# A change to a kernel

A Trainium2 kernel in raw Bass. Each change is traced through the code before it is run; then its result is given, and at the end why.

## The inputs

From the reference program:

~~~python
D_MODEL = 1024
BATCH = 1
SEQ = 1024
DEPTH = 2
DEC_BATCH = 8
DEC_SEQ = 16
PAST_LEN = 1024
CHUNK = 64
A_HEADS = 8
A_KV_HEADS = 2
A_GROUP = A_HEADS // A_KV_HEADS
HEAD_DIM = 64
A_Q = A_HEADS * HEAD_DIM
A_KV = A_KV_HEADS * HEAD_DIM
WINDOW = 128
WIN_CHUNKS = WINDOW // CHUNK
ROPE_DIM = HEAD_DIM // 4
ROPE_THETA = 500000.0
CONV_CH = D_MODEL // 2
CONV_W = 31
M_HEADS = 4
M_WIDTH = D_MODEL
M_DIM = M_WIDTH // M_HEADS
QK_CONV_W = 4
D_FF = 4 * D_MODEL
EVEN_IN = A_Q + 2 * A_KV + 2 * CONV_CH
EVEN_MIX = A_Q + CONV_CH
ODD_IN = 4 * M_WIDTH + 2 * M_HEADS
N_EVEN = (DEPTH + 1) // 2
N_ODD = DEPTH // 2
EPS = 1e-6
kernel_name = 'hybrid_streaming_swa_conformer_mlstm_step'
~~~

The reference program's inputs, by name, type and shape:

~~~text
x_prompt: float32 [1, 1024, 1024]
x_sample: float32 [8, 16, 1024]
cache_swa_k: float32 [1, 8, 128, 2, 64]
cache_swa_v: float32 [1, 8, 128, 2, 64]
state_conv: float32 [1, 8, 30, 512]
state_qk_conv: float32 [1, 8, 3, 2048]
state_mlstm_C: float32 [1, 8, 4, 256, 256]
state_mlstm_n: float32 [1, 8, 4, 256]
state_mlstm_m: float32 [1, 8, 4]
norm_mix_g: float32 [2, 1024]
norm_ffn_g: float32 [2, 1024]
norm_out_g: float32 [1024]
w_in_even: float32 [1, 1024, 1792]
attn_sink: float32 [1, 8]
conv_w: float32 [1, 31, 512]
conv_b: float32 [1, 512]
conv_ln_g: float32 [1, 512]
conv_ln_b: float32 [1, 512]
w_out_even: float32 [1, 1024, 1024]
w_in_odd: float32 [1, 1024, 4104]
qk_conv_w: float32 [1, 4, 2048]
qk_conv_b: float32 [1, 2048]
gate_b_i: float32 [1, 4]
gate_b_f: float32 [1, 4]
mlstm_norm_g: float32 [1, 1024]
w_out_odd: float32 [1, 1024, 1024]
w_ff1: float32 [2, 1024, 4096]
w_ff2: float32 [2, 4096, 1024]
~~~

## The kernel

This version passes the check below. Parts that the changes do not touch are left out, as marked.

~~~python
import concourse.bass as bass
from concourse import mybir
from contextlib import ExitStack
F32 = mybir.dt.float32
F32R = mybir.dt.float32r
ALU = mybir.AluOpType
ACT = mybir.ActivationFunctionType
AX = mybir.AxisListType.X
P = 128
D = 1024
KT = D // P
TP = 1024
NB, TB = 8, 16
T = TP + NB * TB
NT = 3
TN = T // NT
EPS = 1e-6
# ... lines 18 to 27 left out
SLOT_IN = [2, 4, 3, 5]
# ... lines 29 to 34 left out
MD = 256
# ... lines 36 to 68 left out
NCOL = C_MH + MH * 16
K_ID, K_ONE, K_PERM, K_CAUS, K_BLK = range(5)
NK = 5
H_W, H_B, H_G, H_SEL = 0, 16, 20, 22
NH = H_SEL + P
# ... lines 74 to 87 left out
def build(nc, t):
    es = ExitStack()
    with es:
        def sb(name, shape, dt=F32):
            return es.enter_context(nc.sbuf_tensor(name, shape, dt))
        def sem(name):
            return es.enter_context(nc.semaphore(name))
        cols = sb("cols", [P, NCOL])
        mats = sb("mats", [P, NK, P])
        head_par = sb("head_par", [P, NH])
        w_raw = sb("w_raw", [P, 2, D])
        w_hi = sb("w_hi", [P, 2, D], F32R)
        w_lo = sb("w_lo", [P, 2, D], F32R)
        a_hi = sb("a_hi", [P, KT, T], F32R)
        with nc.sbuf_tensor("a_lo", [P, KT, T], F32R) as a_lo:
# ... lines 103 to 108 stand in the diff
            pass
        high = sb("high", [P, HIGH])
        psum = es.enter_context(nc.psum_tensor("psum", [P, 8, 512], F32))
        ident = mats[:, K_ID, :]
        ones = mats[:, K_ONE, :]
        x = low[:, 0:KT * T].rearrange("p (k t) -> p k t", k=KT)
        def carve(buf):
# ... lines 116 to 123 left out
                    v = v.rearrange("p (a b) -> p a b", a=shape[0])
                if len(shape) == 3:
                    v = v.rearrange("p (a b c) -> p a b c", a=shape[0], b=shape[1])
                return v
# ... lines 128 to 133 stand in the diff
        ext = take(CT + 2, EXT)
        vT = take(T)
        take = carve(high)
        qT = take(4, T)
# ... lines 138 to 141 left out
        cos, sin, za, zs = take(T), take(T), take(T), take(T)
# ... lines 143 to 153 left out
        lnsq = low[:, 4 * EXT:4 * EXT + CT * TN].rearrange("p (a b) -> p a b", a=CT)
        take = carve(low)
        mq, mk, mo, mv = take(2, T), take(2, T), take(2, T), take(2, T)
        ks = take(MD)
        take = carve(high)
        vaug = take(NLC + 1, MA)
        qext = take(2, QEXT)
# ... lines 161 to 167 stand in the diff
        mix = take(2, T)
        mneg = take(T)
        rows = mix[:, 0, :]
        eM = take(2, P)
        sT = take(2, P)
        tB = take(2, MA + 1)
# ... lines 174 to 180 stand in the diff
        wcb = take(MH, 16)
        wch = take(16)
        mend = take(16)
        ws8 = take(NB)
        sm = take(2, 8)
        wd = take(MH * 16)
        junk = take(MD)
        Q_INT, Q_WS, Q_G, Q_EM = range(4)
        cols_in, mats_in, cs_tab_in, cache_in, hist_in = [sem(n) for n in (
# ... lines 190 to 206 stand in the diff
                "hi", "mixed")]
        spilled, gates_act, gate_rows, g_out = sem("spilled"), sem("gates_act"), sem("gate_rows"), sem("gate_out")
        par_in, head_set, qconv, qsilu, osig, vtr, vcp = [sem("m_" + n) for n in (
            "par_in", "head_set", "conv", "silu", "ogate", "vtr", "vcopied")]
        qh_in = [sem(f"m_hist_in{i}") for i in range(4)]
        qh_out = [sem(f"m_hist_out{i}") for i in range(4)]
        es_done, e_done, st_done, intra_done, kw_done, ab_done, tb_done, num_done, c_done, cu_done, dn_done, ss_done, \
            sc_own, sc_done, hn_done, ht_done, mix_done = [sem("m_" + n) for n in (
                "scores", "decay", "gated", "intra", "kw", "numer", "inter_scaled", "num", "delta", "state", "den",
# ... lines 216 to 236 stand in the diff
            d = (p_ - p + k) // 2
            if isinstance(c, int) and not 0 <= 2 * (c - d) + p_ < UNITS:
                return None
# ... lines 240 to 260 left out
        def out3(b):
            s = 3 * (b % 2)
            return psum[:, s:s + 3, 0:TN]
        def by3(v):
            return v.rearrange("p (a b) -> p a b", a=NT)
        def gain(m, k):
            return cols[:, C_G + KT * m + k:C_G + KT * m + k + 1]
        def tok(i):
            return slice(i * TN, (i + 1) * TN)
# ... lines 270 to 272 left out
        def _(sp):
            def load(u, s, split):
                if split is not None:
                    sp.wait_ge(w_split, split)
                sp.dma_start(w_raw[:, s, :], t["wall"][u]).then_inc(w_in[s], 16)
# ... lines 278 to 283 left out
        @block.gpsimd
        def _(pool):
            def split(s, loads, units, used):
# ... lines 287 to 293 stand in the diff
                nc.gpsimd.tensor_tensor(w_lo[:, s, :], w_raw[:, s, :], w_hi[:, s, :].bitcast(F32), ALU.subtract)\
                    .then_inc(w_split, 1)
            def single(u, used):
# ... lines 297 to 304 left out
            product_s = kwm[:, 0, 0:NB * TB]
            def tap(n):
                j, r = POOL_TAPS[n]
                src, dst = ext[:, SLOT_IN[j], :], ext[:, j, :]
                sdst = sample(dst[:, TP:T], 0, TB)
                ssrc = src[:, HIST + TP:EXT].rearrange("p (b w) -> p b w", w=HIST + TB)[:, :, r:r + TB]
                w = cols[:, C_CW + CW * j + r:C_CW + CW * j + r + 1]
                if n == 0:
                    pool.wait_ge(cols_in, 16)
                    pool.wait_ge(pads, 1)
                    pool.wait_ge(hist_in, 16 * CT)
                    pool.wait_ge(ext_done, j + 1)
                    cb = cols[:, C_CB + j:C_CB + j + 1]
                    nc.gpsimd.tensor_scalar(dst[:, 0:TP], src[:, 0:TP], w, cb, ALU.mult, ALU.add)\
                        .then_inc(pool_conv, 1)
                    nc.gpsimd.tensor_scalar(sdst, ssrc, w, cb, ALU.mult, ALU.add).then_inc(pool_conv, 1)
                    return
                if n == CW:
                    pool.wait_ge(conv_done, 2 * (DVE_TAPS[3] + T3))
                m = 4 * n - 2
                parts = [(dst[:, 0:TP], src[:, r:r + TP], product_p),
# ... lines 326 to 329 left out
                for q, (o, _, z) in enumerate(parts):
                    pool.wait_ge(pool_conv, m + q + 1)
                    nc.gpsimd.tensor_tensor(o, o, z, ALU.add).then_inc(pool_conv, 1)
# ... lines 333 to 342 left out
            pool.dma_start(vc[:, :, :], t["vcache"]).then_inc(vc_in, 16)
# ... lines 344 to 386 left out
        def _(pe):
            mm = nc.tensor.matmul
            tr = nc.tensor.transpose
            def passes(s, k, kk, b, hi, lo, first, last):
                z = 3 * (b % 2)
                n = 0
                for w, a in ((w_hi, hi), (w_hi, lo), (w_lo, hi)):
                    for i in range(NT):
                        r = mm(psum[:, z + i, 0:TN], w[:, s, k * P:(k + 1) * P], a[:, kk, tok(i)],
# ... lines 396 to 398 left out
            def unit(s, units, b, free, ready=None):
                pe.wait_ge(w_split, units)
                if free is not None:
                    pe.wait_ge(evicted, free)
                for k in range(KT):
                    if ready is not None:
                        ready(k)
                    r = passes(s, k, k, b, a_hi, a_lo, k == 0, k == KT - 1)
                r.then_inc(block_done, 1)
            def aux(n, cells, done=True):
                if n >= 2:
                    pe.wait_ge(aux_read, n - 1)
                bank = 6 + n % 2
                for c in cells:
                    if len(c) == 3:
                        lo_, hi_, (a, b_, st_, sp_) = c
                        r = mm(psum[:, bank, lo_:hi_], a, b_, start=st_, stop=sp_)
                    else:
                        rows_, lo_, hi_, a = c
                        r = tr(psum[0:rows_, bank, lo_:hi_], a, ident)
# ... lines 419 to 426 stand in the diff
                        token_sums(*sums)
                    pe.wait_ge(lo_done, base + k + 1)
# ... lines 429 to 434 stand in the diff
                        unit(u % 2, 8 * c + (u + 1), b, 12 * c + (b - 1))
                    for j in range(4):
                        u = u0 + FK + j
                        pe.wait_ge(w_split, 8 * c + (u + 1))
# ... lines 439 to 446 left out
                with pe.Fori(0, FC - 1) as c:
                    chunk(c)
                    unit(u0 % 2, 8 * c + (u0 + 9), b0, 12 * c + (b0 + 11))
                chunk(FC - 1)
# ... lines 451 to 457 stand in the diff
            def rope(n, b, src):
                pe.wait_ge(evicted, b + 1)
                for i in range(NT):
                    aux(n + i, [(0, TN, (mats[:, K_PERM, :], src[:, tok(i)], True, True))])
            unit(0, 11, 10, 9)
            rope(AX_KROPE, 8, kT)
            pe.wait_ge(evicted, 10)
            for g in range(4):
                aux(AX_V + g, [(P, P * i, P * i + P, vT[:, CH * (4 * g + i):CH * (4 * g + i) + P]) for i in range(4)])
            for g in range(2):
                aux(AX_V + 4 + g, [(TB, P * i, P * i + P, vT[:, TP + TB * (4 * g + i):TP + TB * (4 * g + i + 1)])
                                   for i in range(4)])
            for j in range(1, 4):
                unit((10 + j) % 2, 11 + j, 10 + j, 9 + j)
                rope(AX_QROPE + NT * (j - 1), 9 + j, qT[:, j - 1, :])
            rope(AX_QROPE + NT * 3, 13, qT[:, 3, :])
# ... lines 474 to 477 left out
            def scores(c, p):
# ... lines 479 to 481 left out
                if is_sample(c):
# ... lines 483 to 485 left out
                    pe.wait_ge(kc_done, 1)
# ... lines 487 to 496 left out
            def flip(c, p):
# ... lines 498 to 503 left out
                pe.sem_inc(pe_step, 1)
# ... lines 505 to 513 left out
            def weigh(c, p):
# ... lines 515 to 520 left out
                pe.sem_inc(pe_step, 1)
# ... lines 522 to 534 left out
            def flip_out(c, p):
                pe.wait_ge(o_done, 2 * c + p + 1)
                tr(psum[:, 6 + p, P:2 * P], (obs if is_sample(c) else ob)[:, p, :], ident).then_inc(ot_done, 1)
            def layer_norm(n):
                if n == 2 * NCH + 1:
                    pe.wait_ge(conv_done, 2 * (DVE_TAPS[3] + T3))
                    pe.wait_ge(pool_conv, POOL_STEPS)
                    pe.wait_ge(ptb_done, 2 * NCH - 4)
                for g in {1: (0, 1), 3: (2,), 5: (3,), 6: (4,), 7: (5,)}.get(n - 2 * NCH, ()):
                    i = g % NT
                    if g >= 2:
                        pe.wait_ge(ln_read, g - 1)
                    if g >= NT:
                        pe.wait_ge(ln_sq, i + 1)
                    for j in range(CT):
                        r = mm(psum[:, 3 + 2 * (g % 2), 0:TN], ones, ext[:, j, tok(i)] if g < NT else lnsq[:, j, :],
# ... lines 551 to 560 left out
            pe.wait_ge(aux_read, AX_R1)
            attention_steps(pe, step)
            pe.wait_ge(mixed, 2 * NCH + NB)
            pe.wait_ge(ln_read, 2 * NT)
            def normed_conv(k):
                if k == CT:
                    pe.wait_ge(ln_lo, NT)
            for j in range(2):
                unit(j, U_OUT0 + j + 1, j, B_OUT0 + j - 1, None if j else normed_conv)
            with pe.Fori(1, 4) as i:
                for s in range(2):
# ... lines 572 to 577 stand in the diff
            for g in range(3):
                aux(AX_GT + g, [(P, P * i, P * i + P, rows[:, P * (4 * g + i):P * (4 * g + i + 1)])
                                for i in range(min(4, NLC + 1 - 4 * g))])
            pe.wait_ge(gate_rows, GATE_ROWS)
            aux(AX_WC, [(0, MH * 16, (ones[0:MH, :], wd[0:MH, :], True, True))])
            pe.wait_ge(aux_read, AX_R3)
            def head(h, last):
                def turn(n, src):
                    if n >= 2:
                        pe.wait_ge(vcp, 10 * h + (n - 1))
                    for j in range(2):
                        r = tr(psum[:, 6 + n % 2, P * j:P * j + P], src(j), ident)
                    r.then_inc(vtr, 1)
                for j in range(2, 6):
                    b = B_HEAD + j
                    if j > 2:
                        unit((U_HEAD + j) % 2, 8 * h + (U_HEAD + j + 1), b, 8 * h + (b - 1))
# ... lines 595 to 601 left out
                unit((U_HEAD + 6) % 2, 8 * h + (U_HEAD + 7), b, 8 * h + (b - 1))
# ... lines 603 to 605 left out
                def piece(m):
# ... lines 607 to 610 left out
                    if i == 0:
                        pe.wait_ge(w_split, 8 * h + (U_HEAD + j + 1))
# ... lines 613 to 616 left out
                    for k in range(KT):
                        for q, (w, a) in enumerate(((w_hi, a_hi), (w_hi, a_lo), (w_lo, a_hi))):
                            r = mm(psum[:, PIECE_BANK, 0:TN], w[:, s, k * P:(k + 1) * P], a[:, k, tok(i)],
# ... lines 620 to 643 left out
                def stream(b, c, first):
# ... lines 645 to 651 left out
                    pe.wait_ge(kwm_done, 8 * h + (b + 1))
                    if first:
                        pe.wait_ge(cu_done, 9 * h + (c + 2))
                    else:
                        pe.wait_ge(csu_done, 8 * h + (b + ONE))
# ... lines 657 to 659 left out
                    r.then_inc(csc_done, 1)
# ... lines 661 to 670 left out
                pe.wait_ge(qx_done, h + 1)
                pe.wait_ge(evicted, 8 * h + (B_HEAD + 7))
                for p in range(NLC + 1):
# ... lines 674 to 679 left out
                    if c < NLC:
# ... lines 681 to 687 left out
                        if c >= 1:
                            pe.wait_ge(csu_done, 8 * h + (min(c + (c == NLC - 1), NB) + ONE))
# ... lines 690 to 699 left out
                if not last:
                    pe.wait_ge(mix_done, 9 * h + (9 + ONE))
                    pe.wait_ge(csu_done, 8 * h + (8 + ONE))
                    b = B_HEAD + 10
                    unit((U_HEAD + 2) % 2, 8 * h + (U_HEAD + 11), b, 8 * h + (b - 1))
# ... lines 705 to 708 left out
            pe.wait_ge(csu_done, 8 * MH + ONE)
            for j in range(8):
                u, b = U_OUT1 + j, B_OUT1 + j
# ... lines 712 to 717 stand in the diff
            for counted in [h_done, mix_done, csu_done, mix_out, cp_out] + cs_out + qh_out:
                dve.sem_inc(counted, ONE)
            def rest(m, k, n, src=None, g=None):
                dve.wait_ge(hi_done, n)
# ... lines 722 to 725 left out
            def add_squares(m, k):
                n = KT * m + k
                dve.wait_ge(sq_done, n + 1)
                q = (sq, hid)[k % 2]
                if k == 0:
                    V.tensor_copy(ssq[:, :], q).then_inc(ssq_done, 1)
                else:
# ... lines 733 to 745 stand in the diff
            def residual(b, count, k, x_ready=None):
                dve.wait_ge(block_done, count)
                if x_ready is not None:
                    dve.wait_ge(x_in[k], x_ready)
                V.tensor_tensor(by3(x[:, k, :]), out3(b), by3(x[:, k, :]), ALU.add).then_inc(evicted, 1)
            def ff(b0, m, last):
                hb = FK * FC * (b0 > B_GATE)
                def up(c, j):
                    dve.wait_ge(block_done, 12 * c + (b0 + j + 1))
                    dve.wait_ge(h_done, FK * c + (hb + j + ONE))
                    V.scalar_tensor_tensor(out=by3(hid), in0=out3(b0 + j), scalar=0.0, in1=by3(rbc[:, :]),
# ... lines 757 to 776 left out
            V.memset(ext[:, 2:CT + 2, 0:HIST], 0.0).then_inc(pads, 1)
            token_scale(AX_R0, 0)
            def glu(j):
                project(2 * j, za)
                project(2 * j + 1, zs)
                dve.wait_ge(sig_done, j + 1)
                e = ext[:, SLOT_IN[j], :]
                V.tensor_tensor(e[:, HIST:HIST + TP], za[:, 0:TP], zs[:, 0:TP], ALU.mult)
                V.tensor_tensor(sample(e[:, HIST + TP:EXT], HIST, HIST + TB), sample(za[:, TP:T], 0, TB),
                                sample(zs[:, TP:T], 0, TB), ALU.mult).then_inc(ext_done, 1)
            def conv(j, first, last):
                src, dst = ext[:, SLOT_IN[j], :], ext[:, j, :]
# ... lines 789 to 791 left out
                if first == 0:
                    w = cols[:, C_CW + CW * j:C_CW + CW * j + 1]
                    cb = cols[:, C_CB + j:C_CB + j + 1]
                    dve.wait_ge(ext_done, j + 1)
                    dve.wait_ge(pads, 1)
                    dve.wait_ge(hist_in, 16 * CT)
                    if j > 0:
                        dve.wait_ge(conv_done, n)
                        dve.wait_ge(conv_out[SLOT_IN.index(j)], 32)
                    V.tensor_scalar(dst[:, 0:TP], src[:, 0:TP], w, cb, ALU.mult, ALU.add).then_inc(conv_done, 1)
                    V.tensor_scalar(sdst, ssrc[:, :, 0:TB], w, cb, ALU.mult, ALU.add).then_inc(conv_done, 1)
                    first = 1
                with dve.Fori(first, last) as r:
                    w = cols[:, bass.ds(r + (C_CW + CW * j), 1)]
                    dve.wait_ge(conv_done, 2 * r + (n - 1))
                    V.scalar_tensor_tensor(out=dst[:, 0:TP], in0=src[:, bass.ds(r, TP)], scalar=w,
                                           in1=dst[:, 0:TP], op0=ALU.mult, op1=ALU.add).then_inc(conv_done, 1)
                    dve.wait_ge(conv_done, 2 * r + n)
                    V.scalar_tensor_tensor(out=sdst, in0=ssrc[:, :, bass.ds(r, TB)], scalar=w,
                                           in1=sdst, op0=ALU.mult, op1=ALU.add).then_inc(conv_done, 1)
            def rope(n, dst, tile):
                for i in range(NT):
                    dve.wait_ge(aux_done, n + i + 1)
                    V.tensor_tensor(za[:, tok(i)], psum[:, 6 + (n + i) % 2, 0:TN], sin[:, tok(i)], ALU.mult)\
                        .then_inc(aux_read, 1)
                    V.tensor_tensor(dst[:, tok(i)], dst[:, tok(i)], cos[:, tok(i)], ALU.mult).then_inc(rope_done, 1)
                    dve.wait_ge(aux_read, n + i + 1)
                    dve.wait_ge(rope_done, 2 * (NT * tile + i) + 1)
                    V.tensor_tensor(dst[:, tok(i)], dst[:, tok(i)], za[:, tok(i)], ALU.add).then_inc(rope_done, 1)
# ... lines 821 to 833 left out
            project(10, qT[:, 0, :])
            dve.wait_ge(cs_tab_in, 32)
            rope(AX_KROPE, kT, 0)
# ... lines 837 to 843 stand in the diff
            conv(2, 29, CW)
            conv(3, 0, 7)
            project(11, qT[:, 1, :])
            rope(AX_QROPE, qT[:, 0, :], 1)
            conv(3, 7, 10)
            project(12, qT[:, 2, :])
            rope(AX_QROPE + NT, qT[:, 1, :], 2)
            conv(3, 10, T3)
            project(13, qT[:, 3, :])
            rope(AX_QROPE + 2 * NT, qT[:, 2, :], 3)
            rope(AX_QROPE + 3 * NT, qT[:, 3, :], 4)
            rows_v = zs[:, :]
            def centre(i):
                dve.wait_ge(ln_sum, i + 1)
                for j in range(CT):
                    r = V.scalar_tensor_tensor(out=ext[:, j, tok(i)], in0=psum[:, 3 + 2 * (i % 2), 0:TN],
                                               scalar=-1.0 / (CT * P), in1=ext[:, j, tok(i)],
                                               op0=ALU.mult, op1=ALU.add)
                r.then_inc(ln_read, 1)
            def variance(i):
                n = NT + i
                dve.wait_ge(ln_sum, n + 1)
                V.tensor_scalar(rows_v[:, tok(i)], psum[:, 3 + 2 * (n % 2), 0:TN], 1.0 / (CT * P), EPS,
                                ALU.mult, ALU.add).then_inc(ln_read, 1)
                dve.wait_ge(ln_read, n + 1)
                V.reciprocal(rows_v[:, tok(i)], rows_v[:, tok(i)]).then_inc(ln_v, 1)
            def scaled(i):
                dve.wait_ge(ln_rstd, i + 1)
                V.tensor_tensor(ext[:, 0:CT, tok(i)], ext[:, 0:CT, tok(i)],
                                rows_v[:, tok(i)].unsqueeze(1).to_broadcast([P, CT, TN]), ALU.mult)\
                    .then_inc(ln_scaled, 1)
            def conv_split(i):
                dve.wait_ge(ln_y, CT * (i + 1))
                V.tensor_scalar(a_hi[:, CT:2 * CT, tok(i)], ext[:, 0:CT, tok(i)], 1.0, None, ALU.mult)\
                    .then_inc(ln_hi, 1)
                dve.wait_ge(ln_hi, i + 1)
                V.tensor_tensor(a_lo[:, CT:2 * CT, tok(i)], ext[:, 0:CT, tok(i)],
                                a_hi[:, CT:2 * CT, tok(i)].bitcast(F32), ALU.subtract).then_inc(ln_lo, 1)
# ... lines 882 to 905 left out
            def denominators(c, p):
# ... lines 907 to 913 left out
                V.reciprocal(st[:, p, 12:12 + width], st[:, p, 8:8 + width]).then_inc(den_done, 1)
# ... lines 915 to 956 left out
            dve.wait_ge(rope_done, 2 * NT * 5)
            V.memset(qs[:, :, :, :], 0.0).then_inc(stat_done, 1)
            V.memset(obs[:, :, :], 0.0)
            V.tensor_scalar(nsink, cols[:, C_SINK:C_SINK + 5], -1.0, None, ALU.mult).then_inc(stat_done, 1)
# ... lines 961 to 995 left out
            V.tensor_tensor(by3(gz)[0:64], gsrc[0:64], by3(rbc[:, :])[0:64], ALU.mult).then_inc(evicted, 1)
# ... lines 997 to 1035 left out
            for g in range(3):
                dve.wait_ge(aux_done, AX_GT + g + 1)
                k = min(4, NLC + 1 - 4 * g)
                V.tensor_copy(rtc[:, 4 * g:4 * g + k, :, :],
                              psum[:, 6 + (AX_GT + g) % 2, 0:P * k].rearrange("p (c q r) -> p c q r", c=k, q=4)[:, :, :, 0:MH])\
                    .then_inc(aux_read, 1)
            dve.wait_ge(aux_done, AX_WC + 1)
            V.tensor_copy(wcb[:, :, :], psum[:, 6 + AX_WC % 2, 0:MH * 16].rearrange("p (h i) -> p h i", h=MH))\
                .then_inc(aux_read, 1)
            dve.wait_ge(aux_read, AX_WC + 1)
# ... lines 1046 to 1049 left out
            def head(h, last):
# ... lines 1051 to 1058 left out
                dve.wait_ge(cp_out, 16 * h + ONE)
                V.memset(cst[:, :, :], 0.0).then_inc(cu_done, 1)
                def qk_ext(j):
# ... lines 1062 to 1069 left out
                    V.tensor_tensor(sample(e[:, QH + TP:QEXT], QH, QH + TB), sample(z[:, 2, TP - 2 * TN:TN], 0, TB),
                                    sample(rbc[:, TP:T], 0, TB), ALU.mult).then_inc(evicted, 1)
# ... lines 1072 to 1074 left out
                    dst = mk[:, i, :] if i < 2 else mq[:, i - 2, :]
# ... lines 1076 to 1093 left out
                r.then_inc(qx_done, 1)
                dve.wait_ge(block_done, 8 * h + (B_HEAD + 7))
                V.tensor_tensor(by3(mo[:, 0, :]), out3(B_HEAD + 6), by3(rbc[:, :]), ALU.mult).then_inc(evicted, 1)
                dve.wait_ge(mix_out, 16 * h + ONE)
                def piece(m):
# ... lines 1099 to 1107 left out
                    dst = mo[:, 1, tok(i)] if j == 7 else mv[:, j - 8, tok(i)]
# ... lines 1109 to 1117 left out
                def numerator(p):
# ... lines 1119 to 1121 left out
                    V.tensor_tensor(num[:, s, 0:MA], psum[:, 2, 0:MA], tB[:, s, 0:MA], ALU.add).then_inc(num_done, 1)
# ... lines 1123 to 1130 left out
                    V.reciprocal(sm[:, s, 2:3], sm[:, s, 1:2]).then_inc(dn_done, 1)
# ... lines 1132 to 1136 left out
                def gate_out(p):
# ... lines 1138 to 1140 left out
                    dve.wait_ge(osig, 4 * h + (LC * c // TN + 2))
# ... lines 1142 to 1146 left out
                def updated(b):
                    s = b % NCS
                    dve.wait_ge(csc_done, 8 * h + (b + 1))
                    m = csl[:, s, :].rearrange("p (k e) -> p k e", k=2)
                    V.scalar_tensor_tensor(out=m, in0=m, scalar=wch[:, 8 + b:9 + b], in1=psum[:, 4:6, 0:MA],
                                           op0=ALU.mult, op1=ALU.add).then_inc(csu_done, 1)
                gated(0)
                for p in range(NLC + 1):
# ... lines 1155 to 1158 left out
                    if c < NLC:
                        dve.wait_ge(c_done, 8 * h + (c + 1))
                        V.scalar_tensor_tensor(out=cst[:, :, :], in0=cst[:, :, :], scalar=wch[:, c:c + 1],
                                               in1=psum[:, 4:6, 0:MA], op0=ALU.mult, op1=ALU.add).then_inc(cu_done, 1)
# ... lines 1163 to 1185 left out
            token_scale(AX_R3, 3)
            ff(B_FF1, 4, True)
            token_scale(AX_R4, 4)
            for k in range(KT):
                V.scalar_tensor_tensor(out=x[:, k, :], in0=x[:, k, :], scalar=gain(4, k), in1=rbc[:, :],
                                       op0=ALU.mult, op1=ALU.mult).then_inc(y_done, 1)
        @block.scalar
        def _(act):
            A = nc.scalar.activation
            dma = act.dma_start
            def high_part(m, k, src=None):
                src = x[:, k, :] if src is None else src
                A(a_hi[:, k, :], src, ACT.Copy, scale=1.0 if m is None else gain(m, k)).then_inc(hi_done, 1)
            def square(m, k):
                n = KT * m + k
                if n >= 2:
                    act.wait_ge(ssq_done, n - 1)
# ... lines 1203 to 1209 stand in the diff
                    act.wait_ge(evicted, 12 * c + (b0 + j + 1))
                    A(h_hi[:, j, :], hid, ACT.Square)
                    A(hid, hid, ACT.Square).then_inc(hsq_done, 1)
                with act.Fori(0, FC) as c:
# ... lines 1214 to 1222 left out
            dma(cols[:, :], t["cols"]).then_inc(cols_in, 16)
            dma(mats[:, :, :], t["mats"]).then_inc(mats_in, 16)
            for k in range(KT):
                dma(x[:, k, :], t["x"][k]).then_inc(x_in[k], 16)
            dma(kc[:, :, 0:WIN], t["kcache"]).then_inc(cache_in, 16)
# ... lines 1228 to 1231 left out
                square(0, k)
            act.wait_ge(lo_done, KT)
            act.wait_ge(sq_done, KT)
            for j in range(CT):
# ... lines 1236 to 1242 stand in the diff
                act.wait_ge(evicted, 2 * j + 2)
                A(zs, zs, ACT.Sigmoid).then_inc(sig_done, 1)
                act.wait_ge(ext_done, j + 1)
                e = ext[:, SLOT_IN[j], :]
# ... lines 1247 to 1251 left out
            dma(t["v_p"], vT[:, TP - WIN:TP]).then_inc(kv_out, 16)
            dma(t["v_s"], vT[:, TP:T]).then_inc(kv_out, 16)
            act.wait_ge(kc_done, 1)
            dma(t["k_p"], kT[:, TP - WIN:TP]).then_inc(kv_out, 16)
            dma(t["k_s"], kc[:, :, TB:SK]).then_inc(kv_out, 16)
            def probs(c, p):
# ... lines 1258 to 1267 left out
                for v, a, w in cells:
                    A(pr[:, p, a:a + w], psum[:, p, a:a + w], ACT.Exp, bias=st[:, p, 2 + v:3 + v], scale=ATT_SCALE,
                      accum_out=st[:, p, 6 + v:7 + v])
                col = C_SINK + (4 if is_sample(c) else 2 * p)
                for v, _, _ in cells:
                    r = A(st[:, p, 10 + v:11 + v], cols[:, col + v:col + v + 1], ACT.Exp, bias=st[:, p, 2 + v:3 + v])
                r.then_inc(p_done, 1)
            def copy_first(c, p):
# ... lines 1276 to 1279 left out
                if is_sample(c):
                    A(pT[:, p, 0, :], psum[:, 2 + 2 * p, 0:P], ACT.Copy)
                    r = A(pT[0:TB, p, 1, :], psum[0:TB, 2 + 2 * p, P:2 * P], ACT.Copy)
# ... lines 1283 to 1286 left out
            def result_high(c, p):
                n = 2 * c + p
                act.wait_ge(ot_done, n + 1)
                act.sem_inc(act_step, 1)
# ... lines 1291 to 1293 left out
            def step(c, p):
# ... lines 1295 to 1299 left out
                if 0 <= i < NT:
# ... lines 1301 to 1304 left out
                    if i > 0:
                        act.wait_ge(ln_sum, NT + i)
                    A(lnsq[:, :, :], ext[:, 0:CT, tok(i)], ACT.Square).then_inc(ln_sq, 1)
            attention_steps(act, step)
            for i in range(NT):
                act.wait_ge(ln_v, i + 1)
                A(zs[:, tok(i)], zs[:, tok(i)], ACT.Sqrt).then_inc(ln_rstd, 1)
            for i in range(NT):
                act.wait_ge(ln_scaled, i + 1)
                for j in range(CT):
                    A(ext[:, j, tok(i)], ext[:, j, tok(i)], ACT.Silu, bias=cols[:, C_LB + j:C_LB + j + 1],
                      scale=cols[:, C_LG + j:C_LG + j + 1]).then_inc(ln_y, 1)
            act.wait_ge(ln_lo, NT)
            act.wait_ge(kv_out, 16 * 4)
# ... lines 1319 to 1335 left out
            A(gz[32:36, :], gt[32:36, :], ACT.Abs).then_inc(gact_own, 1)
            act.wait_ge(gact_own, 1)
            A(gz[32:36, :], gz[32:36, :], ACT.Exp, scale=-1.0).then_inc(gact_own, 1)
            act.wait_ge(gact_own, 2)
            A(gz[32:36, :], gz[32:36, :], ACT.Ln, bias=1.0).then_inc(gates_act, 1)
# ... lines 1341 to 1345 left out
            A(wc16[0:MH, :], wc16[0:MH, :], ACT.Exp).then_inc(gates_act, 1)
            dma(t["m_out"], mend[0:MH, :]).then_inc(g_out, 16)
            act.wait_ge(gate_rows, GATE_ROWS + 2)
            def head(h, last):
                act.wait_ge(mix_done, 9 * h + ONE)
                dma(head_par[:, :], t["head_par"][h]).then_inc(par_in, 16)
                def history(i):
                    e = qext[:, i % 2, QH + TP:QEXT].rearrange("p (b w) -> p b w", w=QH + TB)
                    dma(e[:, :, 0:QH], t["qk_hist"][h, i]).then_inc(qh_in[i], 16)
                def sample_in(b):
                    s = b % NCS
                    act.wait_ge(cs_out[s], 16 * CS_USES * h + (16 * (b // NCS) + ONE))
                    dma(csl[:, s, :], t["mem_in"][h, b]).then_inc(cs_in[s], 16)
# ... lines 1359 to 1364 left out
                def turned(n, dst):
                    act.wait_ge(vtr, 10 * h + (n + 1))
                    A(dst, psum[:, 6 + n % 2, 0:MD], ACT.Copy).then_inc(vcp, 1)
                for i in range(4):
# ... lines 1369 to 1380 left out
                    dst = mk[:, i, :] if i < 2 else mq[:, i - 2, :]
                    A(dst, dst, ACT.Silu).then_inc(qsilu, 1)
# ... lines 1383 to 1386 left out
                A(mo[:, 0, :], mo[:, 0, :], ACT.Sigmoid).then_inc(osig, 1)
                act.wait_ge(head_set, 2 * h + 2)
                def decay(p):
                    s = p % 2
                    act.wait_ge(es_done, 9 * h + (p + 1))
                    A(eM[:, s, :], psum[:, s, 0:P], ACT.Exp, bias=rth[:, SEQ[p], Q_G:Q_G + 1]).then_inc(e_done, 1)
# ... lines 1393 to 1409 left out
                def masked_keys(b):
                    if b >= 2:
                        act.wait_ge(csc_done, 8 * h + (b - 1))
                    A(kwm[:, b % 2, :], ks, ACT.Copy, scale=ws8[:, b:b + 1]).then_inc(kwm_done, 1)
                def sample_out(b):
                    s = b % NCS
                    act.wait_ge(csu_done, 8 * h + (b + 1 + ONE))
                    dma(t["mem_s"][h, b], csl[:, s, :]).then_inc(cs_out[s], 16)
                def ogate(m):
# ... lines 1419 to 1422 left out
                    A(mo[:, 1, tok(m)], mo[:, 1, tok(m)], ACT.Sigmoid).then_inc(osig, 1)
# ... lines 1424 to 1426 left out
                for p in range(NLC + 1):
# ... lines 1428 to 1444 left out
                    if last and LAST_O <= p < LAST_O + MH - 1:
                        act.wait_ge(block_done, B_OUT1)
                        act.wait_ge(mix_out, 16 * (MH - 1) + ONE)
# ... lines 1448 to 1454 left out
                dma(t["mem_p"][h], cst[:, :, :]).then_inc(cp_out, 16)
                act.wait_ge(mix_done, 9 * h + (9 + ONE))
                if not last:
                    dma(t["mix_spill"][h], mix[:, :, :]).then_inc(mix_out, 16)
# ... lines 1459 to 1469 left out
            act.wait_ge(cp_out, 16 * MH + ONE)
# ... lines 1471 to 1482 left out
            for k in range(KT):
                act.wait_ge(y_done, k + 1)
                dma(t["y"][k], x[:, k, :]).then_inc(y_out, 16)
# ... lines 1486 to 1493 stand in the diff
    "qk_s": (MH, 4, P, NB, QH), "mem_p": (MH, P, 2, MA), "mem_s": (MH, NB, P, 2 * MA), "m_out": (MH, 16),
    "x_spill": (KT, P, T), "mix_spill": (MH, P, 2, T),
}
def _lay_out(i):
# ... lines 1498 to 1504 left out
    x = np.concatenate([i["x_prompt"][0], i["x_sample"].reshape(NB * TB, D)])
# ... lines 1506 to 1508 left out
    glu = w[:, 768:].reshape(D, 2, CT, P).transpose(0, 2, 1, 3).reshape(D, 2 * half)
    q = w[:, :512].reshape(D, 2, 4, HD).transpose(0, 2, 1, 3).reshape(D, 512)
    wo = i["w_out_even"][0]
    wo = np.concatenate([wo[:512].reshape(2, 4, HD, D).transpose(1, 0, 2, 3).reshape(512, D), wo[512:]])
# ... lines 1513 to 1519 left out
    gates = np.zeros((D, P), w.dtype)
    gates[:, 0:MH] = w[:, 4 * D:4 * D + MH]
    gates[:, 32:32 + MH] = w[:, 4 * D + MH:]
    heads = w[:, :4 * D].reshape(D, 4, MH, MD)[:, [2, 1, 0, 3]].transpose(0, 2, 1, 3).reshape(D, 4 * D)
    units += [by_k(gates), by_k(heads), by_k(i["w_out_odd"][0]), ffn(1)]
    a["wall"] = np.concatenate(units)
# ... lines 1526 to 1561 left out
    cos, sin = np.ones((P, T), np.float32), np.zeros((P, T), np.float32)
# ... lines 1563 to 1626 left out
~~~

## The check

Each version is built for the chip and then run in the instruction-level simulator with its race detector on. The run must end, and the outputs must be finite and agree with the reference within bounds. A version can fail by a data race, a semaphore race, a deadlock, NaN or inf, wrong values, a read of memory that it has not written, or a refusal by the build. The simulator fills memory that was never written with NaN and refuses most reads of bytes that still belong to an earlier tile.

## Change 1, to the kernel above

~~~diff
--- before.py
+++ after.py
@@ -103,6 +103,7 @@
             pass
         back = sb("back", [P, KT, T])
         low = sb("low", [P, LOW])
+        rms = sb("rms", [P, T // P])
         rbc = sb("rbc", [P, T])
         mid = sb("mid", [P, 6784])
         with nc.sbuf_tensor("h_hi", [P, FK, T], F32R) as h_hi, nc.sbuf_tensor("h_lo", [P, FK, T], F32R) as h_lo:
@@ -128,6 +129,7 @@
             return take
         take = carve(mid)
         ssq = take(T)
+        diag = ssq
         sq = take(T)
         hid = take(T)
         take = carve(low)
@@ -161,7 +163,7 @@
         qx = take(2, NB, P)
         cst = take(2, MA)
         csl = take(NCS, 2 * MA)
-        high_end = sb("kwm", [P, 2, MD])
+        kwm = sb("kwm", [P, 2, MD])
         take = carve(high)
         gz, gt, glf, gb, gg, gd, gm, gp = [take(T) for _ in range(8)]
         take = carve(mid)
@@ -174,7 +176,6 @@
         num = take(2, MA + 1)
         kw = take(2, MD)
         hn = take(2, MD)
-        kwm = high_end
         rtc = take(NLC + 1, 4, MH)
         rth = take(NLC + 1, 4)
         wc16 = take(16)
@@ -190,17 +191,18 @@
             "cols_in", "mats_in", "cos_sin_in", "cache_in", "hist_in")]
         x_in = [sem(f"x_in{k}") for k in range(KT)]
         w_in = [sem(f"w_in{s}") for s in range(2)]
-        w_taken, w_high, w_split = sem("w_taken"), sem("w_high"), sem("w_split")
+        split_step, w_high, w_split = sem("split_step"), sem("w_high"), sem("w_split")
         block_done, evicted = sem("block_done"), sem("evicted")
-        sq_done, ssq_copy, ssq_done = sem("sq_done"), sem("ssq_copy"), sem("ssq_done")
-        aux_done, aux_read, rsum_done, rbc_done = [sem(n) for n in ("aux_done", "aux_read", "rsum_done", "rbc_done")]
+        sq_done, ssq_done = sem("sq_done"), sem("ssq_done")
+        aux_done, aux_read, rsum_done, rbc_done, diag_done = [sem(n) for n in (
+            "aux_done", "aux_read", "token_inverse", "token_root", "diag_done")]
         hi_done, lo_done, hsq_done, h_done = [sem(n) for n in ("hi_done", "lo_done", "hsq_done", "h_done")]
-        pads, sig_done, ext_done, conv_done, rope_done, v_in_place, kc_done, kv_out = [sem(n) for n in (
-            "pads", "sig_done", "ext_done", "conv_done", "rope_done", "v_in_place", "kc_done", "kv_out")]
+        pads, sig_done, ext_done, conv_done, rope_done, kc_done, kv_out = [sem(n) for n in (
+            "pads", "sig_done", "ext_done", "conv_done", "rope_done", "kc_done", "kv_out")]
         conv_out = [sem(f"conv_state_out{j}") for j in range(CT)]
         pool_conv, ln_sum, ln_read = sem("pool_conv"), sem("ln_sum"), sem("ln_read")
-        ln_centred, ln_sq, ln_v, ln_rstd, ln_scaled, ln_y, ln_hi, ln_lo = [sem("ln_" + n) for n in (
-            "centred", "sq", "var", "rstd", "scaled", "y", "hi", "lo")]
+        ln_sq, ln_v, ln_rstd, ln_scaled, ln_y, ln_hi, ln_lo = [sem("ln_" + n) for n in (
+            "sq", "var", "rstd", "scaled", "y", "hi", "lo")]
         q_staged, s_done, stat_done, m_done, p_done, t_done, pt_done, ptb_done, pe_step, pv_done, den_done, o_done, ot_done, \
             ahi_done, mixed = [sem("att_" + n) for n in (
                 "staged", "scores", "stat", "max", "probs", "tr", "tr_copied", "tr_last_copied", "step", "pv", "den", "out", "out_tr",
@@ -216,21 +218,21 @@
                 "ss", "pow", "scale", "hn", "hT", "mix")]
         cs_in = [sem(f"m_cs_in{s}") for s in range(NCS)]
         cs_out = [sem(f"m_cs_out{s}") for s in range(NCS)]
-        qx_done, kwm_done, csc_done, csu_done, cp_out, mix_out, mix_in = [sem("m_" + n) for n in (
-            "qx", "kwm", "sample_delta", "sample_state", "prompt_out", "mix_out", "mix_in")]
+        qx_done, kwm_done, csc_done, csu_done, cp_out, mix_out = [sem("m_" + n) for n in (
+            "qx", "kwm", "sample_delta", "sample_state", "prompt_out", "mix_out")]
         gact_own = sem("gates_act_own")
         vc_in, v_old_out, act_step = sem("cached_values_in"), sem("v_old_out"), sem("act_step")
         piece_done, piece_out = sem("piece_done"), sem("piece_out")
         mix_back = [sem(f"mix_back{h}") for h in range(MH)]
         y_done, y_out = sem("y_done"), sem("y_out")
         block = es.enter_context(nc.Block())
-        AX_R0, AX_KROPE, AX_V, AX_QROPE = 0, 3, 6, 12
+        AX_R0, AX_KROPE, AX_V, AX_QROPE = 0, 4, 7, 13
         AX_R1 = AX_QROPE + 4 * NT
-        AX_R2 = AX_R1 + NT
-        AX_GT = AX_R2 + NT
+        AX_R2 = AX_R1 + NT + 1
+        AX_GT = AX_R2 + NT + 1
         AX_WC = AX_GT + 3
         AX_R3 = AX_WC + 1
-        AX_R4 = AX_R3 + NT
+        AX_R4 = AX_R3 + NT + 1
         UNITS = 2 * NCH + NB
         def earlier(c, p, k):
             p_ = (p - k) % 2
@@ -287,7 +289,7 @@
                 pool.wait_ge(w_in[s], loads * 16)
                 if used is not None:
                     pool.wait_ge(block_done, used)
-                pool.sem_inc(w_taken, 1)
+                pool.sem_inc(split_step, 1)
                 nc.gpsimd.tensor_scalar(w_hi[:, s, :], w_raw[:, s, :], 1.0, 1.0, ALU.mult, ALU.mult)\
                     .then_inc(w_high, 1)
                 pool.wait_ge(w_high, units)
@@ -419,8 +421,11 @@
                 r.then_inc(aux_done, 1)
             def token_sums(n, m):
                 pe.wait_ge(ssq_done, KT * (m + 1))
+                aux(n, [(i, i + 1, (ssq[:, P * i:P * (i + 1)], ones[:, 0:1], True, True)) for i in range(T // P)])
+            def spread(n, m):
+                pe.wait_ge(diag_done, m + 1)
                 for i in range(NT):
-                    aux(n + i, [(0, TN, (ones, ssq[:, tok(i)], True, True))])
+                    aux(n + 1 + i, [(0, TN, (ones, diag[:, tok(i)], True, True))])
             def split_ready(base, sums=None):
                 def ready(k):
                     if sums and k == KT - 2:
@@ -429,6 +434,7 @@
                 return ready
             def ff(u0, b0, base, sums):
                 unit(u0 % 2, u0 + 1, b0, b0 - 1, split_ready(base, sums))
+                spread(*sums)
                 def chunk(c):
                     for j in range(1, FK):
                         u, b = u0 + j, b0 + j
@@ -451,7 +457,7 @@
             pe.wait_ge(mats_in, 16)
             unit(0, 1, 0, None, split_ready(0))
             token_sums(AX_R0, 0)
-            unit(1, 2, 1, None)
+            unit(1, 2, 1, None, lambda k: spread(AX_R0, 0) if k == 3 else None)
             with pe.Fori(1, 5) as i:
                 for s in range(2):
                     unit(s, 2 * i + (s + 1), s, 2 * i + (s - 1))
@@ -572,6 +578,7 @@
                     unit(s, 2 * i + (U_OUT0 + s + 1), s, 2 * i + (B_OUT0 + s - 1))
             ff(U_FF0, B_FF0, KT, (AX_R1, 1))
             unit(0, U_GATE + 1, B_GATE, B_GATE - 1, split_ready(2 * KT, (AX_R2, 2)))
+            spread(AX_R2, 2)
             for j in range(3):
                 unit((U_HEAD + j) % 2, U_HEAD + j + 1, B_HEAD + j, B_HEAD + j - 1)
             pe.wait_ge(gates_act, 4)
@@ -712,6 +719,7 @@
                 unit(u % 2, u + 1, b, b - 1, split_ready(3 * KT) if j == 0 else None)
             ff(U_FF1, B_FF1, 4 * KT, (AX_R3, 3))
             token_sums(AX_R4, 4)
+            spread(AX_R4, 4)
         @block.vector
         def _(dve):
             V = nc.vector
@@ -733,13 +741,19 @@
                     dve.wait_ge(ssq_done, n)
                     V.tensor_tensor(ssq[:, :], ssq[:, :], q, ALU.add).then_inc(ssq_done, 1)
             def token_scale(n, m):
+                dve.wait_ge(aux_done, n + 1)
+                V.tensor_scalar(rms[:, :], psum[:, 6 + n % 2, 0:T // P], 1.0 / D, EPS, ALU.mult, ALU.add)\
+                    .then_inc(aux_read, 1)
+                dve.wait_ge(aux_read, n + 1)
+                V.reciprocal(rms[:, :], rms[:, :]).then_inc(rsum_done, 1)
+                dve.wait_ge(rbc_done, m + 1)
+                V.tensor_tensor(diag.rearrange("p (a b) -> p a b", b=P), ident.unsqueeze(1).to_broadcast([P, T // P, P]),
+                                rms[:, :].unsqueeze(2).to_broadcast([P, T // P, P]), ALU.mult).then_inc(diag_done, 1)
                 for i in range(NT):
-                    dve.wait_ge(aux_done, n + i + 1)
-                    V.tensor_scalar(rbc[:, tok(i)], psum[:, 6 + (n + i) % 2, 0:TN], 1.0 / D, EPS, ALU.mult, ALU.add)\
-                        .then_inc(aux_read, 1)
-                dve.wait_ge(aux_read, n + NT)
-                V.reciprocal(rbc[:, :], rbc[:, :]).then_inc(rsum_done, 1)
-                dve.wait_ge(rbc_done, m + 1)
+                    g = n + 1 + i
+                    dve.wait_ge(aux_done, g + 1)
+                    V.tensor_copy(rbc[:, tok(i)], psum[:, 6 + g % 2, 0:TN]).then_inc(aux_read, 1)
+                dve.wait_ge(aux_read, n + 1 + NT)
             def project(b, dst):
                 dve.wait_ge(block_done, b + 1)
                 V.tensor_tensor(by3(dst), out3(b), by3(rbc[:, :]), ALU.mult).then_inc(evicted, 1)
@@ -837,7 +851,7 @@
             for g in range(6):
                 dve.wait_ge(aux_done, AX_V + g + 1)
                 n, dst = (P, v128[:, 4 * g:4 * g + 4, :]) if g < 4 else (TB, v16[0:TB, 4 * g - 16:4 * g - 12, :])
-                V.tensor_copy(dst, psum[0:n, 6 + g % 2, :].rearrange("p (a b) -> p a b", a=4)).then_inc(aux_read, 1)
+                V.tensor_copy(dst, psum[0:n, 6 + (AX_V + g) % 2, :].rearrange("p (a b) -> p a b", a=4)).then_inc(aux_read, 1)
             dve.wait_ge(cache_in, 16)
             dve.wait_ge(rope_done, 2 * NT)
             V.tensor_copy(kc[:, :, WIN:SK], sample(kT[:, TP:T], 0, TB)).then_inc(kc_done, 1)
@@ -1203,7 +1217,7 @@
                 A((sq, hid)[k % 2], x[:, k, :], ACT.Square).then_inc(sq_done, 1)
             def root(m):
                 act.wait_ge(rsum_done, m + 1)
-                A(rbc[:, :], rbc[:, :], ACT.Sqrt).then_inc(rbc_done, 1)
+                A(rms[:, :], rms[:, :], ACT.Sqrt).then_inc(rbc_done, 1)
             def ff(b0, m, last):
                 hb = FK * FC * (b0 > B_GATE)
                 def up(c, j):
@@ -1236,7 +1250,7 @@
                 dma(ext[:, SLOT_IN[j], HIST + TP:EXT].rearrange("p (b w) -> p b w", w=HIST + TB)[:, :, 0:HIST],
                     t["conv_hist"][j]).then_inc(hist_in, 16)
             root(0)
-            act.wait_ge(rbc_done, 1)
+            act.wait_ge(aux_read, AX_KROPE)
             dma(cos, t["cos"]).then_inc(cs_tab_in, 16)
             dma(sin, t["sin"]).then_inc(cs_tab_in, 16)
             for j in range(CT):
@@ -1486,8 +1500,6 @@
             act.wait_ge(y_out, 16 * KT)
             act.wait_ge(g_out, 16)
 F = "float32"
-_SHAPES_IN = ["x", "wall", "cols", "mats", "cos", "sin", "kcache", "vcache", "conv_hist", "head_par", "qk_hist",
-              "mem_in"]
 _OUTS = {
     "y": (KT, P, T), "conv_p": (CT, P, HIST), "conv_s": (CT, P, NB, HIST), "v_p": (P, WIN), "v_s": (P, NB * TB),
     "v_old": (WIN - TB, NB, P), "k_p": (P, WIN), "k_s": (P, NB, WIN), "qk_p": (MH, 4, P, QH),
~~~

### Trace

1. Inventory, in diff order.
- New tensor `rms` [P, 9] F32 between `low` and `rbc`. `diag = ssq` is a second name in `mid`.
- `high_end` becomes `kwm`, and the later alias goes.
- Semaphores: `w_taken` is renamed `split_step`; `ssq_copy`, `v_in_place`, `ln_centred` and `mix_in` go; `diag_done` is added.
- AX_ numbering: each norm uses 4 aux slots instead of 3.
- `token_sums` becomes one aux with nine N=1 matmuls. `spread` is new, with three aux. It is called inside unit 1 at k == 3, after the first unit of `ff`, after the gate unit and at the end.
- `token_scale` now works through `rms`, `diag` and copies to `rbc`.
- The v copy takes bank `6 + (AX_V + g) % 2`.
- `root` works on `rms`. ACT waits `aux_read >= AX_KROPE` before the cos/sin DMAs.
- `_SHAPES_IN` is removed.

2. Names. The unpackings balance: five for aux, seven for pads, seven for ln, six for m_. `kwm` exists before `product_s = kwm[...]`. The removed semaphores have no printed use left; unprinted lines are unchanged by the diff and cannot be checked further.

3. Arithmetic. T = 1152, T // P = 9, TN = 384. Cell i computes `ssq[:, 128i:128i+128].T @ ones[:, 0:1]`, so psum[p, bank, i] is the sum over channels of token 128i+p. For i=0 that is tokens 0..127, for i=4 tokens 512..639, for i=8 tokens 1024..1151. Then `rms[p, a]` = 1/(sum/D+EPS), square-rooted by ACT. `diag[p, 128a+b] = ident[p, b] * rms[p, a]`. `ones.T @ diag` gives rms[b, a] on every partition at token 128a+b, which is what `rbc` held before. Chunks of 384 cover three diagonal blocks each. The values match.

4. Do nine matmuls with start=True in one bank harm one another? The Trainium skill's PSUM page says `first_mm` clears bits over the bank and leaves the data alone. Each cell is a closed group in its own column, so nothing accumulates across cells. The running group of unit 1 lies in banks 3 to 5, because `3 * (b % 2)` is 3 for b=1. `spread` writes banks 6 and 7, so that group keeps its bits.

5. Aux counts. R0 uses 0 for sums and 1, 2, 3 for spread. KROPE is 4..6, V is 7..12, QROPE is 13..24, R1 is 25..28, R2 is 29..32, GT is 33..35, WC is 36, R3 is 37..40, R4 is 41..44. The constants give 4, 7, 13, 25, 29, 33, 36, 37, 41. They agree.
Parity: `rope` uses `(n + i) % 2`, GT and WC use their own numbers, and the v copy, formerly `g % 2` with AX_V even, now includes AX_V = 7. PE writes v group 0 to bank 7 and DVE reads bank 7. This hunk is needed and present.

6. Bank reuse. `aux(n)` waits `aux_read >= n - 1`. First norm: aux(1) writes bank 7, unwaited and never used before. aux(2) writes bank 6 after `aux_read >= 1`, the rms read of aux 0. aux(3) waits 2, the copy of aux 1. Middle case R1: aux(27) waits 26, which is met once DVE has read aux 25. Last: aux(44) waits 43, the copy of aux 42. Other users of banks 6 and 7 include attention (`mixed` is waited before the output units) and the head's turns (entered after `aux_read >= AX_R3` = 37 reads). The flipped parity of R1 and R3 therefore meets no live reader: their sums wait for `ssq_done`, which follows the residuals.

7. DVE chain in `token_scale`. `aux_done >= n+1` precedes the PSUM read. `aux_read >= n+1` precedes the reciprocal, which closes the same-engine read after write. ACT waits `rsum_done >= m+1`, and DVE then waits `rbc_done >= m+1` before reading `rms`. The final `aux_read >= n+1+NT` covers all three `rbc` copies before `project` reads them. With n=0 that wait is 4, reached only after the third copy.

8. Aliasing of `diag` on `ssq`. PE must have finished reading `ssq` when DVE overwrites it: `aux_done >= n+1` comes from the last of the nine matmuls, and the Trainium skill states that matmuls complete in program order. PE's read of `diag` must end before the next norm's `V.tensor_copy(ssq...)`: DVE passes `aux_done` for all three spreads first. Closed both ways.

9. Does DVE read `ident` before its DMA landed? No direct `mats_in` wait is printed on DVE. PE does `pe.wait_ge(mats_in, 16)` before its first aux, and DVE has waited on that aux's `aux_done`. Ordered through PE.

10. cos/sin. Their buffer's carve line is left out. If they lie in `mid`, cos covers `ssq`, and the old `rbc_done >= 1` would now be too early, since `diag` is still to be written. The new wait `aux_read >= AX_KROPE` = 4 means all three spreads are complete and copied. Either layout is safe.
Similarly `mix` and `rows` start `mid`, on top of `diag`, in the R2 stage. Their printed data come from `gz`, evicted using `rbc`, hence after the copies. An unprinted early write cannot be judged.

11. Deadlock. R0: PE stops in unit 1 at k=3 for `diag_done >= 1`. That needs DVE, which needs `aux_done` 1, already issued before unit 1, and ACT's `root(0)`. Before it ACT's printed waits are `lo_done` and `sq_done`, neither fed by unit 1. ACT's `aux_read` wait comes after `root(0)`. In `ff`, `token_sums` is issued at k=6 of the first unit and `spread` after that unit. DVE runs `token_scale(AX_R3, 3)` before `ff`, whose `up` needs a block already finished. The loop chunks contain no spread. R4 is a straight sequence. The exact places of root(1..4) and of the R1 and R2 scales are left out, but the old `up` and gate evictions already needed them before any further eviction.

12. Legality. The diagonal product has two SBUF inputs, both starting at partition 0, so they share a quadrant. Matmul operands are all F32. ACT Sqrt over [128, 9] is plain. `unsqueeze` and `to_broadcast` appear already in `scaled`.

13. Space. `rms` adds 36 bytes per partition, plus any padding. LOW, HIGH and the `C_MH` and `MH` that NCOL is made from are left out, so no total can be formed. The parts that can be estimated bring the sum near 208 KiB, so a small doubt stays. The shifted addresses remain multiples of 4.

14. Weighing. No printed access is unordered and no count is off. The riskiest new access is the `diag` overwrite of `ssq` and its later reuse. It is closed by `dve.wait_ge(aux_done, n + 1)` and `dve.wait_ge(aux_done, g + 1)` inside `token_scale`, and for the tables by `act.wait_ge(aux_read, AX_KROPE)`. Residual doubt: hidden early users of `mid` and SBUF room. The forecast is a pass.

Verdict before the run: it passes the check (chance of passing: 88 in 100).

### Result

The version passed the check.

## Why change 1 passed

A near version deadlocked:

~~~text
DeadlockException: Deadlock detected!
simulate(): machine quiescent with 46 timeline(s) still parked — deadlock:
  core 0 I-10364: parked on SemWait { wait: SyncWait { sync_type: semaphore, id: 136, ant_name: Some("kc_done"), wait_mode: sem_ge_imm, wait_value: Some(1), wait_reg: None }, receive_overhead_ns: 4 }
  core 0 I-11519: parked on SemWait { wait: SyncWait { sync_type: semaphore, id: 117, ant_name: Some("w_split"), wait_mode: sem_ge_reg, wait_value: None, wait_reg: Some("SP_tmp_59") }, receive_overhead_ns: 0 }
[cut]
~~~

From that version to this one:

~~~diff
--- before.py
+++ after.py
@@ -227,5 +227,5 @@
         y_done, y_out = sem("y_done"), sem("y_out")
         block = es.enter_context(nc.Block())
-        AX_R0, AX_KROPE, AX_V, AX_QROPE = 0, 4, 8, 14
+        AX_R0, AX_KROPE, AX_V, AX_QROPE = 0, 4, 7, 13
         AX_R1 = AX_QROPE + 4 * NT
         AX_R2 = AX_R1 + NT + 1
@@ -852,5 +852,5 @@
                 dve.wait_ge(aux_done, AX_V + g + 1)
                 n, dst = (P, v128[:, 4 * g:4 * g + 4, :]) if g < 4 else (TB, v16[0:TB, 4 * g - 16:4 * g - 12, :])
-                V.tensor_copy(dst, psum[0:n, 6 + g % 2, :].rearrange("p (a b) -> p a b", a=4)).then_inc(aux_read, 1)
+                V.tensor_copy(dst, psum[0:n, 6 + (AX_V + g) % 2, :].rearrange("p (a b) -> p a b", a=4)).then_inc(aux_read, 1)
             dve.wait_ge(cache_in, 16)
             dve.wait_ge(rope_done, 2 * NT)
~~~

The fragile place is the aux numbering, because `aux_done` and `aux_read` count every aux in one unbroken sequence. The first norm now takes 0 to 3 and `rope(AX_KROPE, 8, kT)` takes 4 to 6. The next aux issued is therefore number 7, and `AX_V` must be 7.

The near version had `AX_V` at 8, so no aux number 7 existed. PE's first v group passed its wait for `aux_read` 7 and raised `aux_done` only to 8. DVE waited for `AX_V + g + 1` = 9. PE's second group, aux(9), waited for `aux_read` 8 while the count stood at 7. Neither side could move. The copy that ends in `.then_inc(kc_done, 1)` comes later on DVE, which matches the message's park on `kc_done`. The `w_split` park is likely a consequence of the same stop.

With 7, the last K-rope read makes 7 and the first v group makes `aux_done` 8, which is DVE's wait. An odd `AX_V` also flips the banks: PE writes `6 + n % 2`, so group 0 goes to bank 7. `6 + (AX_V + g) % 2` follows it. Keeping `g % 2` with 7 would read the other bank (not run).

The rule comes from the code: each base must equal the number of aux issued before it.

The trace in hindsight. Step 5 decided it: it recounted every base, AX_V = 7 included, and caught the parity of the v copy. It did not spell out the stall that a gap would cause.

Step 11 is false in one place: "ACT's printed waits are `lo_done` and `sq_done`". `square` also holds `act.wait_ge(ssq_done, n - 1)`; DVE feeds it before `token_scale`, so the conclusion stands.

Step 13's "near 208 KiB" was a guess, since LOW and HIGH are left out. Step 10's layout of cos and the places of the later roots in step 11 rested on left-out lines. The pass settles the SBUF room, and that the simulator met no early user of `mid` and no cycle; it settles nothing about the chip.

To carry over. When a change adds slots to a sequence counted by shared semaphores, recount each base constant against the increments actually issued before it, and recheck every reader that derives its bank from a local index instead of the running number.
